# A change to a kernel

A Trainium2 kernel in raw Bass for eight cores. Each change is traced through the code before it is run; then its result is given, and at the end why.

## The inputs

From the reference program:

~~~python
D_MODEL = 1024
BATCH = 1
SEQ = 1024
DEPTH = 1
GMLP_WIDTH = D_MODEL
GMLP_GROUPS = 8
GMLP_GROUP_DIM = GMLP_WIDTH // GMLP_GROUPS
GMLP_CHUNK = 128
HGRN_HEADS = 8
HGRN_DK = 128
HGRN_DV = D_MODEL // HGRN_HEADS
HGRN_KEY_WIDTH = HGRN_HEADS * HGRN_DK
HGRN_VAL_WIDTH = HGRN_HEADS * HGRN_DV
HGRN_CHUNK = 64
HGRN_SCALE = HGRN_DK ** -0.5
N_BRANCHES = 2
D_FF = -(-(8 * D_MODEL) // (3 * 256)) * 256
IN_SIZES = (GMLP_WIDTH, GMLP_WIDTH, HGRN_KEY_WIDTH, HGRN_KEY_WIDTH,
            HGRN_VAL_WIDTH, HGRN_VAL_WIDTH, D_MODEL, D_MODEL)
IN_WIDTH = sum(IN_SIZES)
NORM_EPS = 1e-6
kernel_name = "gmlp_hgrn2_gated_hybrid_block"
_drawn_inputs = setup_inputs
def setup_inputs(seed: int = 0) -> dict:
    key = jax.random.key(seed)
    ks = jax.random.split(key, 16)
    f32 = jnp.float32
    def normal(k, shape, scale):
        return jax.random.normal(k, shape, f32) * scale
    return {
        "x": normal(ks[0], (BATCH, SEQ, D_MODEL), 1.0),
        "norm_mix_g": 1.0 + normal(ks[1], (DEPTH, D_MODEL), 0.05),
        "w_in": normal(ks[2], (DEPTH, D_MODEL, IN_WIDTH), D_MODEL ** -0.5),
        "gmlp_ln_g": 1.0 + normal(ks[3], (DEPTH, GMLP_WIDTH), 0.05),
        "gmlp_ln_b": normal(ks[4], (DEPTH, GMLP_WIDTH), 0.02),
        "gmlp_w_s": normal(ks[5], (DEPTH, GMLP_GROUPS, GMLP_CHUNK, GMLP_CHUNK), GMLP_CHUNK ** -0.5),
        "gmlp_b_s": 1.0 + normal(ks[6], (DEPTH, GMLP_GROUPS, GMLP_CHUNK), 0.1),
        "hgrn_lb_table": normal(ks[7], (DEPTH + 1, HGRN_KEY_WIDTH), 0.5),
        "hgrn_norm_g": 1.0 + normal(ks[8], (DEPTH, HGRN_DV * HGRN_HEADS), 0.05),
        "w_branch_a": normal(ks[9], (DEPTH, GMLP_WIDTH, D_MODEL), GMLP_WIDTH ** -0.5),
        "w_branch_b": normal(ks[10], (DEPTH, HGRN_VAL_WIDTH, D_MODEL), HGRN_VAL_WIDTH ** -0.5),
        "w_out": normal(ks[11], (DEPTH, D_MODEL, D_MODEL), D_MODEL ** -0.5),
        "norm_ffn_g": 1.0 + normal(ks[12], (DEPTH, D_MODEL), 0.05),
        "w_gate_up": normal(ks[13], (DEPTH, D_MODEL, 2 * D_FF), D_MODEL ** -0.5),
        "w_down": normal(ks[14], (DEPTH, D_FF, D_MODEL), D_FF ** -0.5),
        "norm_final_g": 1.0 + normal(ks[15], (D_MODEL,), 0.05),
    }
def setup_inputs(seed=0):
    import zlib
    import numpy as np
    out = dict(_drawn_inputs(seed))
    spreads = {}
    factors = {'gmlp_ln_g': 4.974,
     'gmlp_ln_b': 24.535,
     'hgrn_norm_g': 3.755,
     'gmlp_b_s': 2.959,
     'norm_ffn_g': 2.784}
    for name, (base, spread) in spreads.items():
        noise = np.random.default_rng([zlib.crc32(name.encode()), seed]).standard_normal(out[name].shape)
        drawn = base * np.exp(spread * noise) if base else spread * noise
        out[name] = __import__('jax').numpy.asarray(drawn.astype(out[name].dtype))
    for name, factor in factors.items():
        out[name] = (out[name] * factor).astype(out[name].dtype)
    return out
~~~

## The kernel

This version passes the check below. Parts that the changes do not touch are left out, as marked.

~~~python
from contextlib import ExitStack
import concourse.bass as bass
from concourse import mybir
F32 = mybir.dt.float32
F32R = mybir.dt.float32r
I32 = mybir.dt.int32
ACT = mybir.ActivationFunctionType
ALU = mybir.AluOpType
AX = mybir.AxisListType
P = 128
CORES = 8
T = 1024
# ... lines 13 to 15 left out
D = 1024
KC = D // P
H = 512
# ... lines 19 to 21 left out
D_FF = -(-(8 * D) // (3 * 256)) * 256
FC = D_FF // P
NGU = -(-D_FF // H)
GU_LAST = D_FF - (NGU - 1) * H
# ... lines 26 to 28 left out
UNITS = (["V0"] + [f"F{h}" for h in range(HEADS)] + ["q", "g", "ga", "v", "u", "gb", "V1", "wa", "wb", "wo"]
         + [f"gu{j}" for j in range(NGU)] + ["down"])
OWN_UNITS = ("q", "g", "ga", "v", "u", "gb")
LATE_UNITS = UNITS[UNITS.index("wa"):]
def tiles_of(unit):
# ... lines 34 to 37 left out
    if unit == "down":
        return FC
# ... lines 40 to 42 left out
PAIRS = {
    "wb": [(0, 0), (0, 1), (1, 0), (0, 2), (0, 3), (1, 1), (1, 2), (1, 3)],
    "wo": [(0, 0), (0, 1), (1, 0), (0, 2), (0, 3), (1, 1), (1, 2), (1, 3)],
    "down": [(0, pair) for pair in range(FC // 2 - 1)] + [(1, pair) for pair in range(4)] + [(0, FC // 2 - 1)]
    + [(1, pair) for pair in range(4, FC // 2)],
}
LEFT_DOWN = PAIRS["down"].index((0, FC // 2 - 1))
def pieces(unit, s):
    if unit in PAIRS:
        half, pair = PAIRS[unit][s]
        return [(2 * pair, 0, H, half), (2 * pair + 1, H, H, half)]
    if unit == f"gu{NGU - 1}":
        w = GU_LAST
        return [(k, 2 * w * i + w * half, w, half) for i, k in enumerate((2 * s, 2 * s + 1)) for half in (0, 1)]
    return [(s, H * half, H, half) for half in (0, 1)]
def steps_of(unit, first=0, last=None):
# ... lines 59 to 66 left out
STEPS = (
# ... lines 68 to 73 left out
    + [step for unit in ["wa", "wb", "wo"] + [f"gu{j}" for j in range(NGU)] + ["down"] for step in steps_of(unit)])
def act_steps(j):
    after = UNITS[UNITS.index(f"gu{j}") + 1]
    n = tiles_of(after)
    return [(after, 0), (after, 6), (after, 7)] if n > 7 else [(after, 0), ("down", 1), ("down", 2)]
# ... lines 79 to 94 left out
def done(unit, last=None):
    return DONE[TILE[unit, tiles_of(unit) - 1 if last is None else last]]
# ... lines 97 to 113 left out
    before, had, placed = {}, {}, {}
# ... lines 115 to 124 left out
        before[s] = load
# ... lines 126 to 152 left out
def build(nc, x_t, x_own, w_stream, vectors, rows, final_row, w_spatial, rms_row, out):
    with ExitStack() as ctx:
# ... lines 155 to 164 left out
        ones, ident, causal = sb("ones", [P, P]), sb("ident", [P, P]), sb("causal", [P, P])
# ... lines 166 to 187 left out
        x1_hi, x1_lo, silu0, silu1, act0, act1 = overlay(
            ("x1_hi", [P, KC, P], F32R), ("x1_lo", [P, KC, P], F32R),
            ("silu0", [P, H], F32), ("silu1", [P, H], F32), ("act0", [P, H], F32), ("act1", [P, H], F32))
        raw += overlay(*[(f"x_apart{i}", [P, D], F32) for i in range(KC - X_APART)])
        values = sb("values", [P, KC, H])
        squares_tail = v_norm
        ssq, squares0, squares1 = overlay(("ssq", [P, T], F32), ("squares0", [P, T], F32), ("squares1", [P, T], F32))
        rms_ve, rms_t = squares0, squares1
        m_hi, m_lo, resid = overlay(("m_hi", [P, KC, P], F32R), ("m_lo", [P, KC, P], F32R), ("resid", [P, D], F32))
        k_tok = sb("k_tok", [P, HB, NPC, P])
        act_hi, act_lo = overlay(("act_hi", [P, FC, P], F32R), ("act_lo", [P, FC, P], F32R))
# ... lines 199 to 208 left out
        (final_g,) = overlay(("final_g", [P, D], F32))
# ... lines 210 to 214 left out
        gained = s_gate
# ... lines 216 to 223 left out
        proj = [ctx.enter_context(nc.psum_tensor(f"proj{i}", [P, 2 * H], F32)) for i in range(2)]
        ps_a = ctx.enter_context(nc.psum_tensor("ps_a", [P, 2 * H], F32))
        ps_b = ctx.enter_context(nc.psum_tensor("ps_b", [P, 2 * H], F32))
# ... lines 227 to 231 left out
        w_hi_ready, w_lo_ready, tiles_done = sem("w_hi_ready"), sem("w_lo_ready"), sem("tiles_done")
# ... lines 233 to 260 left out
        x1_ready, x1_turned, x1_hi_ready, x1_lo_ready = (
            sem("x1_ready"), sem("x1_turned"), sem("x1_hi_ready"), sem("x1_lo_ready"))
        silu_ready, act_ready, act_turned, act_hi_ready, act_lo_ready = (
            sem("silu_ready"), sem("act_ready"), sem("act_turned"), sem("act_hi_ready"), sem("act_lo_ready"))
        ms_ready, x2_ready, x2_squared = sem("ms_ready"), sem("x2_ready"), sem("x2_squared")
        x2_gained, fin_step, fin_guess, left_ready, right_ready = (
            sem("x2_gained"), sem("fin_step"), sem("fin_guess"), sem("left_ready"), sem("right_ready"))
# ... lines 268 to 272 left out
        def halved(ap, b):
            return ap[:, H * b:H * b + H]
        def heads_of(b):
            return slice(HB * b, HB * b + HB)
        def v_bank(c):
            return halved([proj[0], ps_a, ps_b, proj[1]][c // 2], c % 2)
        def proj_of(unit):
            if unit[0] == "F":
                return ps_b if unit == "F1" else proj[1]
            return proj[LATE_UNITS.index(unit) % 2 if unit in LATE_UNITS else 0]
        def wait_ended(engine, half, c):
            at = V_ENDS[half].index(c)
            if at < KC - 1:
                engine.wait_ge(v_bank_done, (KC - 1) * half + at + 1)
            else:
                engine.wait_ge(tiles_done, done(f"V{half}"))
# ... lines 289 to 292 left out
        def act_bank(j):
            return halved([ps_a, ps_b][j // 2 % 2], j % 2)
        def block_width(j):
            return GU_LAST if j == NGU - 1 else H
        @block.sync
        def _(sp):
            for kind, t in STREAM:
                if kind == "x0":
                    sp.dma_start(halved(raw[RAW_PLACE["x", 0][0]], t), halved(x_t[:, 0, :], t)).then_inc(x0_loaded[t], 16)
                    continue
                if kind == "w0":
                    sp.dma_start(halved(raw[raw_slot(0)], t), halved(w_stream[0], t)).then_inc(w0_loaded[t], 16)
# ... lines 305 to 309 left out
                elif before:
                    sp.wait_ge(tiles_done, DONE[before[1]])
                elif slot in LATE_RAW:
                    sp.wait_ge(tiles_done, done("V1", LATE_RAW[slot]))
                sp.dma_start(raw[slot][:], x_t[:, t, :] if kind == "x" else w_stream[t]).then_inc(raw_loaded[slot], 16)
            sp.wait_ge(right_ready, 1)
            sp.dma_start(out[:, LEFT:D], gained[:, LEFT:D]).then_inc(out_stored, 16)
            sp.wait_ge(left_ready, 1)
            sp.dma_start(out[:, 0:LEFT], gained[:, 0:LEFT]).then_inc(out_stored, 16)
            sp.wait_ge(out_stored, 32)
        @block.gpsimd
        def _(pool):
# ... lines 322 to 324 left out
            nc.gpsimd.memset(ident[:], 0.0).then_inc(pool_const, 1)
            nc.gpsimd.memset(causal[:], 1.0).then_inc(pool_const, 1)
            pool.wait_ge(pool_const, 2)
            nc.gpsimd.affine_select(out=ident[:], in_=ident[:], compare_op=ALU.not_equal, fill=1.0, base=0,
# ... lines 329 to 353 left out
            pool.dma_start(resid[:], x_own).then_inc(late_loaded, 16)
            pool.dma_start(final_g[:], final_row.broadcast_to([P, D])).then_inc(late_loaded, 16)
        @block.scalar
        def _(act):
            def split_hi(t):
# ... lines 359 to 361 left out
                if before:
                    act.wait_ge(tiles_done, DONE[before[1]])
                elif h in LATE_HI:
                    act.wait_ge(tiles_done, done("V1", LATE_HI[h]))
                nc.scalar.copy(w_hi[h][:], raw[slot][:]).then_inc(w_hi_ready, 1)
            def split_w0(b):
                act.wait_ge(w0_loaded[b], 16)
                nc.scalar.copy(halved(w_hi[hi_slot(0)], b), halved(raw[raw_slot(0)], b)).then_inc(w0_hi_ready, 1)
            def split_x0(b):
                act.wait_ge(x0_loaded[b], 16)
                nc.scalar.activation(halved(h_hi[:, 0, :], b), halved(raw[RAW_PLACE["x", 0][0]], b), ACT.Copy,
# ... lines 373 to 378 left out
            def square_x(k):
                if k >= 3:
                    act.wait_ge(ssq_step, k - 2)
                nc.scalar.activation((squares_of(k) if k else ssq)[:], raw[RAW_PLACE["x", k][0]][:], ACT.Square
# ... lines 383 to 386 left out
            def read_values(half):
                if half:
# ... lines 389 to 392 left out
                for c in READ_ACT[half]:
                    wait_ended(act, half, c)
                    if half == 0 and c == 0:
# ... lines 396 to 404 left out
            def read_own(unit, out, func, scale):
                act.wait_ge(tiles_done, done(unit))
# ... lines 407 to 411 left out
                nc.scalar.activation(out, proj_of(unit)[:], func, scale=scale).then_inc(own_read, 1)
            def keep_state(b):
# ... lines 414 to 416 left out
                nc.scalar.copy(state[:], by_head(halved(ps_b, 0))).then_inc(state_ready, 1)
# ... lines 418 to 436 left out
            def square_o(b):
                act.wait_ge(o_done, b + 1)
                act.wait_ge(cum_ready, b + 1)
                nc.scalar.activation(o_sq[:], by_head(halved(ps_b, 0)), ACT.Square).then_inc(o_sq_ready, 1)
# ... lines 441 to 449 left out
            def silu_block(j):
                unit, w = f"gu{j}", block_width(j)
                act.wait_ge(tiles_done, done(unit))
# ... lines 453 to 455 left out
                nc.scalar.activation([silu0, silu1][j % 2][:, 0:w], proj_of(unit)[:, 0:w], ACT.Silu,
# ... lines 457 to 460 left out
            act.dma_start(halved(raw[raw_slot(0)], 0), halved(w_stream[0], 0)).then_inc(w0_loaded[0], 16)
# ... lines 462 to 480 left out
            for i, (unit, s) in enumerate(STEPS):
# ... lines 482 to 511 left out
                elif at == ("wa", 7):
                    act.wait_ge(ya_ready, 1)
                    split_turned(o_hi[1][:], halved(ps_b, 1), o_turned, 2, o_hi_ready)
                elif at == ("wb", 6):
                    split_turned(m_hi[:, 0:4, :], halved(ps_a, 0), m_turned, 1, m_hi_ready)
                elif at == ("wo", 0):
                    split_turned(m_hi[:, 4:8, :], halved(ps_a, 1), m_turned, 2, m_hi_ready)
                elif at == ("wo", 5):
                    split_x1(0)
                elif at == ("gu0", 1):
                    split_x1(1)
                elif at == ("gu0", 7):
                    guess(R_FFN, small_r[:, 0:1], small_ve[:, 0:1])
                for j in range(NGU):
                    if at == act_steps(j)[0]:
                        silu_block(j)
                    if at == act_steps(j)[2]:
                        split_act(j)
                for t in SPLITS_AT[i]:
                    split_hi(t)
                if at == ("F1", 1):
                    sigmoid_f(0)
                elif at == ("q", 1):
                    sigmoid_f(1)
                elif at == ("g", 2):
                    sigmoid_f(2)
                elif at == ("g", 3):
                    act.wait_ge(q_turned, 1)
                    nc.scalar.copy(qry[:], by_head(ps_b[:])).then_inc(qry_ready, 1)
                elif at == ("ga", 1):
                    sigmoid_f(3)
                elif at == ("ga", 4):
                    log_f(0)
                elif at == ("ga", 6):
                    exps(0)
                elif at == ("v", 0):
                    keep_state(0)
                elif at == ("v", 1):
                    copy_cross(0)
                    sigmoid_f(4)
                elif at == ("v", 4):
                    square_o(0)
                elif at == ("v", 5):
                    guess(R_HEADS[0], small_r[:], small_ve[:])
                elif at == ("F5", 7):
                    split_turned(o_hi[0][:], halved(ps_b, 1), o_turned, 1, o_hi_ready)
                elif at == ("u", 1):
                    sigmoid_f(5)
                elif at == ("u", 2):
                    guess(R_LN, small_r[:, 0:1], small_ve[:, 0:1])
                elif at == ("gb", 1):
                    sigmoid_f(6)
                elif at == ("gb", 6):
                    split_turned(a_hi[:], ps_b[:], a_turned, 1, a_hi_ready)
                elif at == ("V1", 0):
                    sigmoid_f(7)
                elif at == ("V1", 2):
                    log_f(1)
                elif at == ("V1", 4):
# ... lines 571 to 580 stand in the diff
            nc.scalar.activation(small_r[:, 0:1], x2_sums[:, 1:2], ACT.Abs_reciprocal_sqrt, scale=1.0 / D,
                                 bias=small_t[:, 1:2]).then_inc(fin_guess, 1)
            act.wait_ge(fin_step, 5)
            act.wait_ge(x2_gained, 1)
            nc.scalar.activation(gained[:, 0:LEFT], gained[:, 0:LEFT], ACT.Copy, scale=small_r[:, 1:2]
                                 ).then_inc(left_ready, 1)
        @block.vector
        def _(dve):
            def split_lo(t):
                hi, lo, src = w_hi[hi_slot(t)], w_lo(t), raw[raw_slot(t)]
                dve.wait_ge(w_hi_ready, t)
                nc.vector.tensor_tensor(lo[:], src[:], f32(hi[:]), ALU.subtract).then_inc(w_lo_ready, 1)
            def split_w0(b):
                hi, lo, src = (halved(a, b) for a in (w_hi[hi_slot(0)], w_lo(0), raw[raw_slot(0)]))
                dve.wait_ge(w0_hi_ready, b + 1)
                nc.vector.tensor_tensor(lo, src, f32(hi), ALU.subtract).then_inc(w0_lo_ready, 1)
            def split_x0(b):
                dve.wait_ge(h_hi_ready, b + 1)
                nc.vector.scalar_tensor_tensor(out=halved(h_lo[:, 0, :], b), in0=halved(raw[RAW_PLACE["x", 0][0]], b),
                                               scalar=vecs[:, V_MIX, 0:1], in1=f32(halved(h_hi[:, 0, :], b)),
                                               op0=ALU.mult, op1=ALU.subtract).then_inc(h_lo_ready, 1)
            def split_x(k):
                dve.wait_ge(h_hi_ready, k + 2)
                nc.vector.scalar_tensor_tensor(out=h_lo[:, k, :], in0=raw[RAW_PLACE["x", k][0]][:],
                                               scalar=vecs[:, V_MIX, k:k + 1], in1=f32(h_hi[:, k, :]),
                                               op0=ALU.mult, op1=ALU.subtract).then_inc(h_lo_ready, 1)
            def add_squares(k):
                dve.wait_ge(sq_ready, k + 1)
                if k > 1:
                    dve.wait_ge(ssq_step, k - 1)
                nc.vector.tensor_tensor(ssq[:], ssq[:], squares_of(k)[:], ALU.add).then_inc(ssq_step, 1)
            def refine(n, r, ve, tmp):
                dve.wait_ge(root_guess, n + 1)
                nc.vector.tensor_tensor(tmp, r, r, ALU.mult).then_inc(root_step, 1)
                dve.wait_ge(root_step, 4 * n + 2)
                nc.vector.scalar_tensor_tensor(out=tmp, in0=ve, scalar=-0.5, in1=tmp, op0=ALU.mult, op1=ALU.mult
                                               ).then_inc(root_step, 1)
                dve.wait_ge(root_step, 4 * n + 3)
                nc.vector.scalar_tensor_tensor(out=r, in0=tmp, scalar=1.5, in1=r, op0=ALU.add, op1=ALU.mult
                                               ).then_inc(root_step, 1)
                dve.wait_ge(root_step, 4 * n + 4)
            def lower_bounds():
                dve.wait_ge(vec_loaded, 16)
                nc.vector.tensor_tensor(lb_tmp[:, 0, :], vecs[:, V_LB0, :], vecs[:, V_LB1, :], ALU.max
                                        ).then_inc(lb_step, 1)
                dve.wait_ge(lb_step, 1)
                nc.vector.tensor_tensor(lb_tmp[:, 1:3, :], vecs[:, V_LB0:V_LB1 + 1, :],
                                        lb_tmp[:, 0:1, :].broadcast_to([P, 2, KC]), ALU.subtract).then_inc(lb_step, 1)
            def lower_bounds_end():
                dve.wait_ge(lb_exp, 1)
                nc.vector.tensor_tensor(lb_tmp[:, 3, :], lb_tmp[:, 1, :], lb_tmp[:, 2, :], ALU.add).then_inc(lb_step, 1)
# ... lines 632 to 636 left out
                nc.vector.tensor_scalar(one_minus_lb[:], lb[:], -1.0, 1.0, ALU.mult, ALU.add).then_inc(lb_step, 1)
                dve.wait_ge(lb_step, 6)
            def read_values(half):
                if half:
# ... lines 641 to 644 left out
                for c in READ_DVE[half]:
                    wait_ended(dve, half, c)
                    nc.vector.tensor_copy(values[:, c, :], v_bank(c)).then_inc(v_read_dve, 1)
            def mean_squares():
                dve.wait_ge(row_done, 1)
                nc.vector.tensor_scalar(rms_ve[:], ps_a[:], 1.0 / D, EPS, ALU.mult, ALU.add).then_inc(row_step, 1)
            def first_norm():
# ... lines 652 to 657 left out
                nc.vector.scalar_tensor_tensor(out=inv_rms[:], in0=rms_t[:], scalar=1.5, in1=inv_rms[:],
                                               op0=ALU.add, op1=ALU.mult).then_inc(row_step, 1)
# ... lines 660 to 662 left out
            def scale_f(h):
                dve.wait_ge(tiles_done, done(f"F{h}"))
# ... lines 665 to 668 left out
                nc.vector.tensor_tensor(fgt[h % 2][:], proj_of(f"F{h}")[:], inv_rms[:], ALU.mult).then_inc(f_scaled, 1)
# ... lines 670 to 672 left out
            def forget_gates(h):
                f = fgt[h % 2]
                dve.wait_ge(f_sig, h + 1)
                nc.vector.tensor_scalar(f_own[:, h, :], f[:, 0:OWN], one_minus_lb[:, h:h + 1], lb[:, h:h + 1],
                                        ALU.mult, ALU.add).then_inc(f_own_ready, 1)
                nc.vector.tensor_scalar(f[:, OWN:T], f[:, OWN:T], one_minus_lb[:, h:h + 1], lb[:, h:h + 1],
                                        ALU.mult, ALU.add).then_inc(f_ready, 1)
            def forget_keys(h):
# ... lines 681 to 686 left out
                nc.vector.tensor_tensor_scan(decay[:, 1:1 + PAST], f[:, OWN:T], zero[:].broadcast_to([P, PAST]), 1.0,
                                             ALU.mult, ALU.add).then_inc(decay_ready, 1)
# ... lines 689 to 704 left out
            def ln_stats():
                dve.wait_ge(own_read, OWN_UNITS.index("v") + 1)
                for b in range(2):
                    nc.vector.bn_stats(stats[:, b, :], halved(v_norm, b)).then_inc(bn_step, 1)
# ... lines 709 to 711 left out
                nc.vector.tensor_scalar(small_ve[:, 0:1], mean_var[:, 1:2], EPS, None, ALU.add).then_inc(root_step, 1)
            def ln_apply():
# ... lines 714 to 719 left out
                nc.vector.scalar_tensor_tensor(out=v_norm[:], in0=v_norm[:], scalar=small_r[:, 0:1], in1=ln_b[:],
                                               op0=ALU.mult, op1=ALU.add).then_inc(z_ready, 1)
            def add_spatial_bias():
                dve.wait_ge(mixed_done, 1)
                dve.wait_ge(ln_step, 1)
                nc.vector.tensor_tensor(by_head(mixed[:]), by_head(ps_b[:]),
                                        vecs[:, V_BS, :, None].broadcast_to([P, KC, P]), ALU.add).then_inc(mix_ready, 1)
# ... lines 727 to 730 left out
            def split_turned(out, bank, hi, hi_ready, count, ready):
                dve.wait_ge(hi_ready, count)
                nc.vector.tensor_tensor(out, by_head(bank), f32(hi), ALU.subtract).then_inc(ready, 1)
            def split_x1(b):
                dve.wait_ge(x1_hi_ready, b + 1)
                for c in range(4 * b, 4 * b + 4):
                    last = nc.vector.scalar_tensor_tensor(out=x1_lo[:, c, :], in0=ps_b[:, P * c:P * c + P],
# ... lines 738 to 742 left out
            def own_sums(b):
# ... lines 744 to 748 left out
                nc.vector.tensor_scalar(key[:], f_own[:, heads_of(b), :], -1.0, 1.0, ALU.mult, ALU.add
# ... lines 750 to 753 left out
                nc.vector.tensor_tensor_scan(cum[:].rearrange(flat), keep[:].rearrange(flat), logf[:].rearrange(flat),
                                             0.0, ALU.mult, ALU.add).then_inc(cum_ready, 1)
# ... lines 756 to 779 left out
            def own_scores(b):
# ... lines 781 to 784 left out
                nc.vector.copy_predicated(scores[:], causal[:].bitcast(I32)[:, None, :].broadcast_to([P, HB, P]),
                                          by_head(halved(ps_b, 1))).then_inc(diag_ready, 1)
            def head_norm(b):
# ... lines 788 to 792 left out
                nc.vector.tensor_tensor(o_tok[:], by_head(halved(ps_b, 0)), by_head(halved(s_gate, b)), ALU.mult
                                        ).then_inc(o_gated, 1)
                nc.vector.tensor_reduce(small_t[:], o_sq[:], AX.X, ALU.add).then_inc(o_sum, 1)
                dve.wait_ge(o_sum, b + 1)
                nc.vector.tensor_scalar(small_ve[:], small_t[:], 1.0 / P, EPS, ALU.mult, ALU.add).then_inc(root_step, 1)
# ... lines 798 to 802 left out
            def gate_ya():
                dve.wait_ge(tiles_done, done("wa"))
                dve.wait_ge(own_read, OWN_UNITS.index("ga") + 1)
                nc.vector.tensor_tensor(ya_gated[:], proj_of("wa")[:], gate_a[:], ALU.mult).then_inc(ya_ready, 1)
            def merge(b):
                dve.wait_ge(tiles_done, done("wb") - (0 if b else 3))
                dve.wait_ge(own_read, OWN_UNITS.index("gb") + 1)
                nc.vector.tensor_tensor(halved(gate_b, b), halved(proj_of("wb"), b), halved(gate_b, b), ALU.mult
                                        ).then_inc(yb_ready, 1)
                dve.wait_ge(yb_ready, b + 1)
                dve.wait_ge(ya_ready, 1)
                nc.vector.tensor_tensor(halved(gate_b, b), halved(gate_b, b), halved(ya_gated, b), ALU.add
                                        ).then_inc(m_ready, 1)
            def add_residual(b):
                dve.wait_ge(tiles_done, done("wo") - (0 if b else 3))
                dve.wait_ge(late_loaded, 32)
                nc.vector.tensor_tensor(halved(resid, b), halved(proj_of("wo"), b), halved(resid, b), ALU.add
                                        ).then_inc(x1_ready, 1)
            def row_stats(b):
                dve.wait_ge(x1_ready, b + 1)
                nc.vector.bn_stats(stats[:, b, :], halved(resid, b)).then_inc(bn_step, 1)
            def row_mean_square():
                dve.wait_ge(bn_step, 5)
                nc.vector.bn_aggr(mean_var[:], stats[:].rearrange("p a b -> p (a b)")).then_inc(bn_step, 1)
                dve.wait_ge(bn_step, 6)
                nc.vector.scalar_tensor_tensor(out=small_t[:, 0:1], in0=mean_var[:, 0:1], scalar=mean_var[:, 0:1],
                                               in1=mean_var[:, 1:2], op0=ALU.mult, op1=ALU.add).then_inc(ms_ready, 1)
                dve.wait_ge(ms_ready, 1)
                nc.vector.tensor_scalar(small_ve[:, 0:1], small_t[:, 0:1], EPS, None, ALU.add).then_inc(root_step, 1)
            def ffn_norm():
                refine_to = small_r[:, 0:1]
                dve.wait_ge(root_guess, R_FFN + 1)
                nc.vector.tensor_tensor(small_t[:, 0:1], refine_to, refine_to, ALU.mult).then_inc(root_step, 1)
                dve.wait_ge(root_step, 4 * R_FFN + 2)
                nc.vector.scalar_tensor_tensor(out=small_t[:, 0:1], in0=small_ve[:, 0:1], scalar=-0.5,
                                               in1=small_t[:, 0:1], op0=ALU.mult, op1=ALU.mult).then_inc(root_step, 1)
                dve.wait_ge(root_step, 4 * R_FFN + 3)
                nc.vector.scalar_tensor_tensor(out=inv_ffn[:], in0=small_t[:, 0:1], scalar=1.5, in1=refine_to,
                                               op0=ALU.add, op1=ALU.mult).then_inc(root_step, 1)
                dve.wait_ge(root_step, 4 * R_FFN + 4)
            def hidden(j):
                unit, w = f"gu{j}", block_width(j)
                dve.wait_ge(silu_ready, j + 1)
                if j >= 2:
                    dve.wait_ge(act_turned, j - 1)
                nc.vector.scalar_tensor_tensor(out=[act0, act1][j % 2][:, 0:w], in0=proj_of(unit)[:, H:H + w],
                                               scalar=inv_ffn[:], in1=[silu0, silu1][j % 2][:, 0:w],
                                               op0=ALU.mult, op1=ALU.mult).then_inc(act_ready, 1)
            def split_act(j):
                n = block_width(j) // P
# ... lines 853 to 866 stand in the diff
                                        ).then_inc(fin_step, 1)
            def final_norm():
                rest, ve = small_t[:, 1:2], small_ve[:, 0:1]
                guessed, root, tmp = small_r[:, 0:1], small_r[:, 1:2], small_t[:, 0:1]
                dve.wait_ge(x2_squared, 2)
                dve.wait_ge(fin_step, 1)
                nc.vector.tensor_scalar(ve, x2_sums[:, 1:2], 1.0 / D, rest, ALU.mult, ALU.add).then_inc(fin_step, 1)
                dve.wait_ge(fin_step, 2)
                dve.wait_ge(fin_guess, 1)
                nc.vector.scalar_tensor_tensor(out=tmp, in0=guessed, scalar=ve, in1=guessed, op0=ALU.mult, op1=ALU.mult
                                               ).then_inc(fin_step, 1)
                dve.wait_ge(fin_step, 3)
                nc.vector.tensor_scalar(tmp, tmp, -0.5, 1.5, ALU.mult, ALU.add).then_inc(fin_step, 1)
                dve.wait_ge(fin_step, 4)
                nc.vector.tensor_tensor(root, guessed, tmp, ALU.mult).then_inc(fin_step, 1)
                dve.wait_ge(x2_gained, 2)
                nc.vector.tensor_scalar(gained[:, LEFT:D], gained[:, LEFT:D], tmp, guessed, ALU.mult, ALU.mult
                                        ).then_inc(right_ready, 1)
            lower_bounds()
            for kind, t in FIRST_SPLITS:
                if kind == "w0":
                    split_w0(t)
                elif kind == "x0":
                    split_x0(t)
                elif kind == "x":
                    split_x(t)
                    if t > 1:
                        add_squares(t - 1)
                else:
                    split_lo(t)
                if (kind, t) == ("x", 3):
                    lower_bounds_end()
            add_squares(KC - 1)
            for i, (unit, s) in enumerate(STEPS):
                at = (unit, s)
                ahead = STEPS[min(i + BEHIND, len(STEPS) - 1)]
                if at == ("F0", 0):
                    read_values(0)
                elif at == ("F0", 2):
                    mean_squares()
                elif at == ("F1", 0):
                    scale_f(0)
                elif at == ("q", 0):
                    scale_f(1)
                elif at == ("g", 0):
                    scale_f(2)
                elif at == ("ga", 0):
                    scale_f(3)
                elif at == ("v", 0):
# ... lines 916 to 931 left out
                elif at == ("wa", 6):
                    split_turned(o_lo[1][:], halved(ps_b, 1), o_hi[1][:], o_hi_ready, 2, o_lo_ready)
                elif at == ("wb", 1):
                    merge(0)
                elif at == ("wb", 3):
                    split_turned(m_lo[:, 0:4, :], halved(ps_a, 0), m_hi[:, 0:4, :], m_hi_ready, 1, m_lo_ready)
                    merge(1)
                elif at == ("wb", 5):
                    split_turned(m_lo[:, 4:8, :], halved(ps_a, 1), m_hi[:, 4:8, :], m_hi_ready, 2, m_lo_ready)
# ... lines 941 to 982 left out
                elif at == ("ga", 2):
                    forget_gates(3)
                elif at == ("F4", 1):
                    forget_keys(3)
                elif at == ("ga", 4):
                    own_sums(0)
                elif at == ("ga", 6):
                    keys_by_token(3)
                elif at == ("ga", 7):
                    own_keys(0)
                elif at == ("v", 1):
                    own_scores(0)
                elif at == ("v", 2):
                    forget_gates(4)
                elif at == ("F5", 1):
                    forget_keys(4)
                elif at == ("v", 4):
                    head_norm(0)
                elif at == ("v", 6):
                    head_norm_end(0)
                elif at == ("F5", 5):
                    keys_by_token(4)
                elif at == ("u", 0):
                    split_turned(o_lo[0][:], halved(ps_b, 1), o_hi[0][:], o_hi_ready, 1, o_lo_ready)
                elif at == ("u", 1):
                    ln_stats()
                elif at == ("u", 3):
                    ln_apply()
                elif at == ("u", 4):
                    forget_gates(5)
                elif at == ("F6", 3):
                    forget_keys(5)
                elif at == ("F6", 7):
                    keys_by_token(5)
                elif at == ("gb", 1):
                    add_spatial_bias()
                elif at == ("gb", 2):
                    gate_u()
                elif at == ("gb", 3):
                    forget_gates(6)
                elif at == ("F7", 2):
                    forget_keys(6)
                elif at == ("F7", 5):
                    split_turned(a_lo[:], ps_b[:], a_hi[:], a_hi_ready, 1, a_lo_ready)
                elif at == ("F7", 7):
                    keys_by_token(6)
                elif at == ("V1", 0):
                    forget(7)
                elif at == ("V1", 3):
                    own_sums(1)
# ... lines 1033 to 1042 stand in the diff
        def _(pe):
            def wait_tile(t):
                pe.wait_ge(w_hi_ready, t)
                pe.wait_ge(w_lo_ready, t)
            def wait_v_read(half, c):
                by_act = c in READ_ACT[half]
                order = (READ_ACT if by_act else READ_DVE)
                pe.wait_ge(v_read_act if by_act else v_read_dve, (len(order[0]) if half else 0) + order[half].index(c) + 1)
            def value_step(half, k):
                t = TILE[f"V{half}", k // 2]
                if half or k > 1:
                    wait_tile(t)
                else:
                    pe.wait_ge(w0_hi_ready, k + 1)
                    pe.wait_ge(w0_lo_ready, k + 1)
                if half == 0:
                    pe.wait_ge(h_hi_ready, k + 2)
                    if k > 1:
                        pe.wait_ge(h_lo_ready, k + 2)
                hi, lo = w_hi[hi_slot(t)], w_lo(t)
                chunks = [(c, slice(P * c, P * c + P)) for c in range(KC)]
                w = slice(H * (k % 2), H * (k % 2) + H)
                def product(c, k):
                    if k == 0:
                        wait_bank(c)
                    tok = chunks[c][1]
                    nc.tensor.matmul(v_bank(c), h_hi[:, k, tok], hi[:, w], start=(k == 0), stop=False)
                    nc.tensor.matmul(v_bank(c), h_hi[:, k, tok], lo[:, w], start=False, stop=False)
                    return nc.tensor.matmul(v_bank(c), h_lo[:, k, tok], hi[:, w], start=False, stop=(k == KC - 1))
                def wait_bank(c):
                    if c == 0:
                        pe.wait_ge(own_read, len(OWN_UNITS))
                    elif c == 2:
                        pe.wait_ge(k_tok_ready, 7)
                    elif c == 4:
                        pe.wait_ge(a_lo_ready, 1)
                    elif c == 6:
                        pe.wait_ge(f_scaled, HEADS)
                order = V_ENDS[half]
                if half == 0 and k == 1:
                    for c, tok in chunks:
                        nc.tensor.matmul(v_bank(c), h_hi[:, k, tok], hi[:, w], start=False, stop=False)
                    for c, tok in chunks:
                        nc.tensor.matmul(v_bank(c), h_hi[:, k, tok], lo[:, w], start=False, stop=False)
                    pe.wait_ge(h_lo_ready, k + 2)
                    for c, tok in chunks:
                        last = nc.tensor.matmul(v_bank(c), h_lo[:, k, tok], hi[:, w], start=False, stop=False)
                    last.then_inc(tiles_done, 1)
                    return
                for c in order if k == KC - 1 else range(KC):
# ... lines 1093 to 1095 left out
                if k % 2:
                    last.then_inc(tiles_done, 1)
            def first_values():
                hi, lo = w_hi[hi_slot(0)][:, 0:H], w_lo(0)[:, 0:H]
                pe.wait_ge(w0_hi_ready, 1)
                for b in range(2):
                    chunks = [(c, slice(P * c, P * c + P)) for c in range(4 * b, 4 * b + 4)]
                    pe.wait_ge(h_hi_ready, b + 1)
                    for c, tok in chunks:
                        nc.tensor.matmul(v_bank(c), h_hi[:, 0, tok], hi, start=True, stop=False)
# ... lines 1106 to 1109 left out
                    for c, tok in chunks:
                        nc.tensor.matmul(v_bank(c), h_lo[:, 0, tok], hi, start=False, stop=False)
            def wait_free(unit):
                after_values = {"F0": (0, (6, 7)), "F1": (0, (4, 5)), "q": (0, (0, 1)), "wa": (1, (0, 1)), "wb": (1, (6, 7))}
                if unit in after_values:
                    half, chunks = after_values[unit]
                    for c in chunks:
                        wait_v_read(half, c)
# ... lines 1118 to 1123 left out
                elif unit == "wo":
                    pe.wait_ge(ya_ready, 1)
                elif unit == "gu0":
                    pe.wait_ge(yb_ready, 2)
                elif unit == "gu1":
                    pe.wait_ge(x1_ready, 2)
                elif unit in LATE_UNITS:
                    pe.wait_ge(act_ready, int(LATE_UNITS[LATE_UNITS.index(unit) - 2][2:]) + 1)
            def forget_step(h, k):
                t = TILE[f"F{h}", 0]
                if k == 0:
                    wait_tile(t)
                    wait_free(f"F{h}")
                out, ws = proj_of(f"F{h}"), slice(P * k, P * k + P)
                hi, lo = w_hi[hi_slot(t)][:, ws], w_lo(t)[:, ws]
                for b in range(2):
                    nc.tensor.matmul(halved(out, b), hi, halved(h_hi[:, k, :], b), start=(k == 0), stop=False)
                for b in range(2):
                    nc.tensor.matmul(halved(out, b), hi, halved(h_lo[:, k, :], b), start=False, stop=False)
                for b in range(2):
                    last = nc.tensor.matmul(halved(out, b), lo, halved(h_hi[:, k, :], b), start=False,
                                            stop=(k == KC - 1))
                if k == KC - 1:
                    last.then_inc(tiles_done, 1)
            def wait_input(unit, k):
                if unit == "wa" and k == 0:
                    pe.wait_ge(a_hi_ready, 1)
                    pe.wait_ge(a_lo_ready, 1)
                elif unit == "wb" and k % 4 == 0:
                    pe.wait_ge(o_hi_ready, k // 4 + 1)
                    pe.wait_ge(o_lo_ready, k // 4 + 1)
                elif unit == "wo" and k % 4 == 0:
                    pe.wait_ge(m_hi_ready, k // 4 + 1)
                    pe.wait_ge(m_lo_ready, k // 4 + 1)
                elif unit == "gu0" and k % 4 == 0:
                    pe.wait_ge(x1_hi_ready, k // 4 + 1)
                    pe.wait_ge(x1_lo_ready, k // 4 + 1)
                elif unit == "down" and k % 4 == 0:
                    pe.wait_ge(act_hi_ready, k // 4 + 1)
                    pe.wait_ge(act_lo_ready, k // 4 + 1)
            def stationary(unit, k):
                if unit in ("wa", "wb", "wo", "down") or unit[:2] == "gu":
                    if unit == "wb":
                        return o_hi[k // HB][:, k % HB, :], o_lo[k // HB][:, k % HB, :]
                    hi, lo = {"wa": (a_hi, a_lo), "wo": (m_hi, m_lo), "down": (act_hi, act_lo)}.get(unit, (x1_hi, x1_lo))
                    return hi[:, k, :], lo[:, k, :]
                return h_hi[:, k, 0:OWN], h_lo[:, k, 0:OWN]
            def own_tile(unit, s):
                t = TILE[unit, s]
                wait_tile(t)
# ... lines 1174 to 1179 stand in the diff
                for k in sorted({p[0] for p in parts}):
                    wait_input(unit, k)
# ... lines 1182 to 1188 stand in the diff
                        last = nc.tensor.matmul(out[:, H * half:H * half + w], b, hi[:, c:c + w], start=False,
                                                stop=(k == last_k))
                last.then_inc(tiles_done, 1)
            def sum_squares():
                pe.wait_ge(const_ready, 4)
                pe.wait_ge(ssq_step, KC - 1)
                wait_v_read(0, 2)
                wait_v_read(0, 3)
                for b in range(2):
                    last = nc.tensor.matmul(halved(ps_a, b), ones[:], halved(ssq, b), start=True, stop=True)
                last.then_inc(row_done, 1)
            def turn_keys(h):
                pe.wait_ge(k_ready, h + 1)
                if h == 0:
                    pe.wait_ge(row_step, 1)
                elif h == 7:
                    wait_v_read(1, 2)
                    wait_v_read(1, 3)
                else:
                    pe.wait_ge(k_tok_ready, h)
                    if h == HB:
                        pe.wait_ge(cross_ready, 1)
                for c in range(NPC):
                    last = nc.tensor.transpose(ps_a[:, P * c:P * c + P],
                                               fgt[h % 2][:, OWN + P * c:OWN + P * c + P], ident[:])
                last.then_inc(k_turned, 1)
            def add_state(b):
                pe.wait_ge(k_tok_ready, HB * b + HB)
                for c in range(KC):
                    wait_v_read(b, c)
                if b == 0:
                    pe.wait_ge(qry_ready, 1)
                for i in range(HB):
                    for c in range(NPC):
                        last = nc.tensor.matmul(ps_b[:, P * i:P * i + P], k_tok[:, i, c, :],
                                                values[:, 1 + c, P * i:P * i + P], start=(c == 0), stop=(c == NPC - 1))
                last.then_inc(ds_done, 1)
            def mix():
                pe.wait_ge(z_ready, 1)
                pe.wait_ge(const_ready, 6)
                pe.wait_ge(o_lo_ready, 1)
                for g in range(KC):
                    gs = slice(P * g, P * g + P)
                    last = nc.tensor.matmul(ps_b[:, gs], spatial[:, gs], v_norm[:, gs], start=True, stop=True)
                last.then_inc(mixed_done, 1)
            def turn(out, src, count, done):
                for c in range(count):
                    cs = slice(P * c, P * c + P)
                    last = nc.tensor.transpose(out[:, cs], src[:, cs], ident[:])
                last.then_inc(done, 1)
            def own_scores(b):
# ... lines 1240 to 1246 left out
                for i in range(HB):
                    last = nc.tensor.matmul(ps_b[:, H + P * i:H + P * i + P], k_mid[:, i, :], q_mid[:, i, :],
# ... lines 1249 to 1265 left out
            def turn_o(b):
                pe.wait_ge(o_ready, b + 1)
                pe.wait_ge(diag_ready, b + 1)
                turn(halved(ps_b, 1), o_tok[:].rearrange("p h n -> p (h n)"), HB, o_turned)
            def turn_merged(b):
                pe.wait_ge(m_ready, b + 1)
                pe.wait_ge(cross_ready, 2)
                turn(halved(ps_a, b), halved(gate_b, b), 4, m_turned)
            def turn_x1(b):
                pe.wait_ge(x1_ready, b + 1)
                pe.wait_ge(o_gated, 2)
                pe.wait_ge(o_lo_ready, 2)
                turn(halved(ps_b, b), halved(resid, b), 4, x1_turned)
# ... lines 1279 to 1354 left out
def kernel(x, norm_mix_g, w_in, gmlp_ln_g, gmlp_ln_b, gmlp_w_s, gmlp_b_s, hgrn_lb_table, hgrn_norm_g,
# ... lines 1356 to 1361 left out
    source = {"v": v, "u": u, "q": q, "g": g, "ga": ga, "gb": gb, "wb": np.asarray(w_branch_b)[0],
              "wa": np.asarray(w_branch_a)[0], "wo": np.asarray(w_out)[0], "down": np.asarray(w_down)[0]}
    stream = np.zeros((N_TILES, P, D), np.float32)
    for unit in UNITS:
        for s in range(tiles_of(unit)):
            tile = stream[TILE[unit, s]]
            if unit[0] == "V":
                cols = slice(H * int(unit[1:]), H * int(unit[1:]) + H)
                for n in range(2):
                    tile[:, H * n:H * n + H] = i[P * (2 * s + n):P * (2 * s + n) + P, cols]
# ... lines 1372 to 1374 left out
            else:
                for k, c, w, half in pieces(unit, s):
                    rows = slice(P * k, P * k + P)
                    if unit[:2] == "gu":
                        at = H * int(unit[2:])
                        tile[:, c:c + w] = [gate, up][half][rows, at:at + w]
                    else:
                        tile[:, c:c + w] = source[unit][rows, H * half:H * half + w]
# ... lines 1383 to 1408 left out
~~~

## The check

Each version is built for the chip and then run in the instruction-level simulator with its race detector on. The run must end, and the outputs must be finite and agree with the reference within bounds. A version can fail by a data race, a semaphore race, a deadlock, NaN or inf, wrong values, a read of memory that it has not written, or a refusal by the build. The simulator fills memory that was never written with NaN and refuses most reads of bytes that still belong to an earlier tile.

## Change 1, to the kernel above

~~~diff
--- before.py
+++ after.py
@@ -571,10 +571,12 @@
                     exps(1)
             nc.scalar.activation(warm[:], ones[:, 0:1], ACT.Abs_reciprocal_sqrt)
             for b in range(2):
-                act.wait_ge(x2_ready, b + 1)
                 if b:
+                    act.wait_ge(tiles_done, done("down"))
                     act.wait_ge(x2_squared, b)
-                nc.scalar.activation(halved(squares_tail, b), halved(resid, b), ACT.Square,
+                else:
+                    act.wait_ge(x2_ready, 1)
+                nc.scalar.activation(halved(squares_tail, b), halved(proj_of("down") if b else resid, b), ACT.Square,
                                      accum_out=x2_sums[:, b:b + 1]).then_inc(x2_squared, 1)
             act.wait_ge(x2_squared, 2)
             act.wait_ge(fin_step, 1)
@@ -853,14 +855,17 @@
                 ks = slice(4 * j, 4 * j + n)
                 split_turned(act_lo[:, ks, :], act_bank(j)[:, 0:n * P], act_hi[:, ks, :], act_hi_ready, j + 1,
                              act_lo_ready)
-            def add_ffn(b):
-                dve.wait_ge(tiles_done, done("down", FC - 1 if b else LEFT_DOWN))
-                nc.vector.tensor_tensor(halved(resid, b), halved(proj_of("down"), b), halved(resid, b), ALU.add
+            def add_ffn():
+                dve.wait_ge(tiles_done, done("down", LEFT_DOWN))
+                nc.vector.tensor_tensor(halved(resid, 0), halved(proj_of("down"), 0), halved(resid, 0), ALU.add
                                         ).then_inc(x2_ready, 1)
             def gain(b):
-                dve.wait_ge(x2_ready, b + 1)
-                nc.vector.tensor_tensor(halved(gained, b), halved(resid, b), halved(final_g, b), ALU.mult
-                                        ).then_inc(x2_gained, 1)
+                if b:
+                    dve.wait_ge(tiles_done, done("down"))
+                else:
+                    dve.wait_ge(x2_ready, 1)
+                nc.vector.tensor_tensor(halved(gained, b), halved(proj_of("down") if b else resid, b),
+                                        halved(final_g, b), ALU.mult).then_inc(x2_gained, 1)
             def first_half_sum():
                 dve.wait_ge(x2_squared, 1)
                 nc.vector.tensor_scalar(small_t[:, 1:2], x2_sums[:, 0:1], 1.0 / D, EPS, ALU.mult, ALU.add
@@ -1033,10 +1038,9 @@
                 elif at == ("V1", 5):
                     own_keys(1)
                 elif at == ("down", LEFT_DOWN + 1):
-                    add_ffn(0)
+                    add_ffn()
                     gain(0)
             first_half_sum()
-            add_ffn(1)
             gain(1)
             final_norm()
         @block.tensor
@@ -1174,6 +1178,9 @@
                 if s == 0:
                     wait_free(unit)
                 out = proj_of(unit)
+                if unit == "down" and s == 0:
+                    pe.wait_ge(x1_ready, 2)
+                    nc.tensor.matmul(halved(out, 1), ident[:], halved(resid, 1), start=True, stop=False)
                 hi, lo = w_hi[hi_slot(t)], w_lo(t)
                 parts = pieces(unit, s)
                 last_k = FC - 1 if unit == "down" else KC - 1
@@ -1182,7 +1189,7 @@
                     a, b = stationary(unit, k)
                     mine = [p[1:] for p in parts if p[0] == k]
                     for c, w, half in mine:
-                        nc.tensor.matmul(out[:, H * half:H * half + w], a, hi[:, c:c + w], start=(k == 0), stop=False)
+                        nc.tensor.matmul(out[:, H * half:H * half + w], a, hi[:, c:c + w], start=(k == 0 and not (unit == "down" and half == 1)), stop=False)
                     for c, w, half in mine:
                         nc.tensor.matmul(out[:, H * half:H * half + w], a, lo[:, c:c + w], start=False, stop=False)
                     for c, w, half in mine:
~~~

### Trace

1. The diff in order.
 - ACT tail: pass b=0 still squares `halved(resid, 0)` after `x2_ready` 1. Pass b=1 squares `halved(proj_of("down"), 1)` in PSUM, after `tiles_done` at `done("down")` and `x2_squared` 1.
 - DVE `add_ffn`: only half 0 remains, and `x2_ready` now ends at 1.
 - DVE `gain(1)`: waits for `done("down")` and reads PSUM half 1 and `final_g`, writing the right half of `gained`.
 - DVE tail: `add_ffn(1)` is gone.
 - PE `own_tile`: at `("down", 0)` it waits `x1_ready` 2 and multiplies `ident` by `halved(resid, 1)` into half 1 with `start=True`.
 - PE first product: `start` is off for half 1 of `down`.

2. Sizes and banks. `D_FF` = 11·256 = 2816, `FC` = 22, `NGU` = 6. `LATE_UNITS` is wa, wb, wo, gu0 to gu5, down, so `down` has index 9 and uses `proj[1]`. Each half is 512 fp32, or 2048 bytes, exactly one bank. `LEFT_DOWN` is 10 + 4 = 14.

3. Is `proj[1]` free for the new first write? `wait_free("down")` comes before it. The unit at index 7 is gu4, so it waits `act_ready` 5. `hidden(4)` raises that count after reading gu4's up half, and it had waited for `silu_ready` 5, which follows the ACT read of the gate half. gu5 sits in `proj[0]`. Both banks are therefore idle when the identity product is issued.

4. Is the seed right? A matmul gives `ident.T @ resid`, which is `resid`, with 128 partitions on both sides and 512 columns. Both operands are fp32 in SBUF and the output is fp32 in PSUM. `ident` already serves as the transposes' identity, and `turn_x1` has read all of `resid` through it. `x1_ready` 2 is raised by `add_residual(1)`, the last write to the right half before this read. The only later write to `resid` printed is `add_ffn`, on half 0. The operand is written and stable.

5. Do the written-bits keep the seed? Half 1 is one bank on all four quadrants. The identity product clears its bits, writes and sets them. Pairs 0 to 9 of half 0 follow; the k=0 product has `start=True`, but its output is the other bank, and a clear covers only the bank written. At s=10 the pair is (1, 0): k=0 hi now has `start=False`, finds the bits set and adds. The lo and low-stationary products add likewise. At s=14 pair (0, 10) ends half 0 with k=21. The last step, s=21, is (1, 10), k=20 and 21, with `stop` at k=21. TensorE completes matmuls in program order, so the seed is down before s=10. Half 1 finally holds x1 plus the FFN output, which is what `resid` held before.

6. Could half 0 be touched badly? `add_ffn()` waits `done("down", 14)` and reads half 0, which receives nothing later. The PE goes on in half 1, a different bank. `gain(0)` waits `x2_ready` 1 and reads SBUF. ACT squares the same SBUF half; two SBUF reads do not disturb each other. This part closes on the bank split.

7. Do the counts still close? `x2_ready` reaches 1 and both remaining waits ask for 1. `x2_squared` gets 1 and 2 from ACT in order, and ACT waits for 1 before its second increment. `x2_gained` gets 1 and 2 from DVE alone. `fin_step` keeps its order: `first_half_sum` raises 1, and `final_norm` raises 2 to 5. `tiles_done` reaches `done("down")` on the PE with no wait on anything the tail produces. No cycle and no ambiguous count appears.

8. Are the operands legal? `gain(1)` has one tensor input in PSUM and one in SBUF, which VectorE allows. ACT may read PSUM and writes `squares_tail` and `x2_sums` in SBUF. `final_g` was covered by `late_loaded` 32 in `add_residual` on the same engine.

9. What orders the two new readers of `proj[1]` half 1? ACT, b=1:
 `act.wait_ge(tiles_done, done("down"))`, `act.wait_ge(x2_squared, b)`, then Square from that bank.
 DVE: `first_half_sum()` waits `x2_squared` 1, then `gain(1)` does `dve.wait_ge(tiles_done, done("down"))` and reads the same bank, all 128 partitions.
 Before, the only PSUM reader was `add_ffn(1)`; ACT and `gain(1)` both read SBUF `resid` after `x2_ready` 2. The removed wait and copy kept ACT away from PSUM.

10. Does another count separate them? ACT's Square raises `x2_squared` to 2, but `gain(1)` precedes the wait for 2, which sits in `final_norm`. `gain(1)` raises `x2_gained` to 2, and ACT asks only for 1, after its Square. `fin_step` 1 comes before `gain(1)` and ACT waits for it only after the Square. Neither read is ordered with the other.

11. Do they meet in time? Half 0 was finished seven tiles earlier, so `x2_squared` 1 and the small `fin_step` 1 can be long done. Both engines can then stand at the same `tiles_done` value and start together on 512 columns. The Trainium skill's page "PSUM — Partial Sum Buffer" says that any two engines on one bank and quadrant at once raise `PSUM_COLLISION`, ScalarE read against VectorE read included. The printed ordering elsewhere respects this: `hidden` reads the up bank after `silu_ready`, and the DVE `split_turned` waits `hi_ready` before rereading ACT's bank.

12. Weighing. The arithmetic, seed, start flags and counts hold. The remaining fault is the unordered pair of reads of one PSUM bank by ACT and DVE, released by the same increment. The values alone would come out right, so the outcome rests on the bank conflict being reported for reads against reads. The forecast is a failure as a PSUM bank conflict in the tail.

Verdict before the run: it fails with a data race (chance of passing: 17 in 100).

### Result

The version failed with a data race.

~~~text
PsumBankConflict: PSUM bank conflict (core 0): Activation READ(proj1) and the earlier DVE READ(proj1) both use PSUM bank 3, partitions 0-31, and nothing orders them: the earlier instruction is DVE instruction #329 and engine Activation is only synchronized with DVE instructions through #326.
Prior Instruction I-1780 : DVE TensorTensor wait:S[tiles_done]>=154 out=[dt.float32@s_gate_set+512:[[1024, 128], [1, 512]]] in=[dt.float32@proj1_set+512:[[1024, 128], [1, 512]], dt.float32@final_g_set+512:[[1024, 128], [1, 512]]] op=AluOpType.mult  update:S[x2_gained]++1
Current Instruction I-1076 : ACT Activation wait:S[x2_squared]>=1 out=[dt.float32@v_norm_set+512:[[1024, 128], [1, 512]], dt.float32@x2_sums_set+1:[[2, 128], [1, 1]]] in=[dt.float32@proj1_set+512:[[1024, 128], [1, 512]], 0, 1, 0] func=ActivationFunctionType.Square  update:S[x2_squared]++1
~~~

## Trying a fix

Steps 9 to 11 found it: I-1780 is `gain(1)`, waiting only for `tiles_done` 154; I-1076 is ACT's second Square, on bank 3 too. The repair must order them. `gain(1)` waiting for `x2_squared` 2 does so; `final_norm` needs that count next anyway.

~~~diff
--- before.py
+++ after.py
@@ -863,4 +863,5 @@
                 if b:
                     dve.wait_ge(tiles_done, done("down"))
+                    dve.wait_ge(x2_squared, 2)
                 else:
                     dve.wait_ge(x2_ready, 1)
~~~

`x2_squared` reaches 2 only when ACT's Square has finished with bank 3, so `gain(1)` reads it alone. ACT needs only `tiles_done` and its own first count before that Square, so no cycle arises, and no total changes. The remaining risk is a fault the conflict hid, such as the fp32 identity product opening a group of F32R products. It weighs little, since the arithmetic and the written-bits hold. Chance of passing: 90 in 100.

The patched version passed the check.

The run confirms that `dve.wait_ge(x2_squared, 2)` orders the two reads of the bank and that no second fault was hidden behind them; the patched version was not run on a chip. The patch cures the fault. It gives up the overlap of `gain(1)` with ACT's second Square and keeps the seed and both PSUM reads. A wait for `x2_gained` 2 before that Square is another place, not tried.

## Why change 1 failed

The rule comes from the Trainium skill's page "PSUM — Partial Sum Buffer": two engines may not use one bank and quadrant unordered, two reads included. Before the change only `add_ffn(1)` read the right half of the result of `down` in PSUM; ACT and `gain(1)` waited for `x2_ready` 2 and read SBUF `resid`. On a chip, overlapping reads raise status 1004 and mostly return wrong data.

The trace in hindsight. The forecast was right. Steps 9 and 10 decided it: the two reads share one release, and none of `x2_squared`, `x2_gained` or `fin_step` orders them. One clause of step 12 needs a limit: "The values alone would come out right". That is true of the arithmetic, but on a chip it holds only where the reads do not collide. The result settles the doubt left in step 12, whether a read against a read is reported. The patched version keeps the identity seed and the start flags and passes, so the check accepts them there, as steps 4 and 5 had argued.

To carry over. When a change lets consumers read a result straight from PSUM instead of from an SBUF copy, list every engine that now reads or writes that bank, and for each pair of accesses by two engines that share a 32-partition quadrant of it find the wait that orders them, reads against reads included.
